# A change to a kernel

A Trainium2 kernel in raw Bass for eight cores. Each change is traced through the code before it is run; then its result is given, and at the end why.

## The reference

~~~python
import math
import jax, jax.numpy as jnp
from jax import lax
import numpy as np
D_MODEL = 1024
BATCH = 32
SEQ = 2048
DEPTH = 1
A_WIDTH = D_MODEL
A_HEADS = 8
A_HEAD_DIM = A_WIDTH // A_HEADS
CHUNK = 128
B_WIDTH = D_MODEL // 2
B_GROUP = 16
B_GROUPS = B_WIDTH // B_GROUP
STATE = 64
DT_MIN = 1e-3
DT_MAX = 1e-1
EPS = 1e-6
IN_COLS = 3 * A_WIDTH + 2 * B_WIDTH + 2 * D_MODEL
SPLITS = (A_WIDTH, 2 * A_WIDTH, 3 * A_WIDTH, 3 * A_WIDTH + B_WIDTH,
          3 * A_WIDTH + 2 * B_WIDTH, 3 * A_WIDTH + 2 * B_WIDTH + D_MODEL)
kernel_name = "hybrid_gmlp_s5_gated_block"
def rmsnorm(x, g):
    xf = x.astype(jnp.float32)
    y = xf * lax.rsqrt(jnp.mean(xf * xf, axis=-1, keepdims=True) + EPS)
    return (y * g.astype(jnp.float32)).astype(x.dtype)
def layernorm(x, g, b):
    xf = x.astype(jnp.float32)
    mu = jnp.mean(xf, axis=-1, keepdims=True)
    xc = xf - mu
    y = xc * lax.rsqrt(jnp.mean(xc * xc, axis=-1, keepdims=True) + EPS)
    return (y * g.astype(jnp.float32) + b.astype(jnp.float32)).astype(x.dtype)
def gmlp_spatial_gating(u, v, ln_g, ln_b, w_s, b_s):
    bsz, seq, _ = v.shape
    v = layernorm(v, ln_g, ln_b)
    vc = v.reshape(bsz, seq // CHUNK, CHUNK, A_HEADS, A_HEAD_DIM)
    causal = jnp.tril(jnp.ones((CHUNK, CHUNK), dtype=bool))
    w = jnp.where(causal[None], w_s, 0)
    mixed = jnp.einsum('hts,bcshd->bcthd', w, vc) + jnp.transpose(b_s)[:, :, None]
    return u * mixed.reshape(bsz, seq, A_WIDTH)
def s5_scan(xb, lam_re, lam_im, log_dt, b_re, b_im, c_re, c_im, d_skip):
    bsz, seq, _ = xb.shape
    f32 = jnp.float32
    u = xb.astype(f32).reshape(bsz, seq, B_GROUPS, B_GROUP)
    dt = jnp.exp(log_dt.astype(f32))[:, None]
    lr = lam_re.astype(f32)
    li = lam_im.astype(f32)
    mag = jnp.exp(lr * dt)
    ab_re = mag * jnp.cos(li * dt)
    ab_im = mag * jnp.sin(li * dt)
    den = lr * lr + li * li
    nr = ab_re - 1.0
    ni = ab_im
    k_re = ((nr * lr + ni * li) / den)[..., None]
    k_im = ((ni * lr - nr * li) / den)[..., None]
    br = b_re.astype(f32)
    bi = b_im.astype(f32)
    bb_re = k_re * br - k_im * bi
    bb_im = k_re * bi + k_im * br
    bu_re = jnp.einsum('gph,bsgh->bsgp', bb_re, u)
    bu_im = jnp.einsum('gph,bsgh->bsgp', bb_im, u)
    a_re = jnp.broadcast_to(ab_re[None, None], (1, seq, B_GROUPS, STATE))
    a_im = jnp.broadcast_to(ab_im[None, None], (1, seq, B_GROUPS, STATE))
    def combine(e1, e2):
        ar1, ai1, br1, bi1 = e1
        ar2, ai2, br2, bi2 = e2
        return (ar1 * ar2 - ai1 * ai2,
                ar1 * ai2 + ai1 * ar2,
                ar2 * br1 - ai2 * bi1 + br2,
                ar2 * bi1 + ai2 * br1 + bi2)
    _, _, h_re, h_im = lax.associative_scan(combine, (a_re, a_im, bu_re, bu_im), axis=1)
    y = (jnp.einsum('ghp,bsgp->bsgh', c_re.astype(f32), h_re)
         - jnp.einsum('ghp,bsgp->bsgh', c_im.astype(f32), h_im))
    y = y.reshape(bsz, seq, B_WIDTH) + d_skip.astype(f32) * xb.astype(f32)
    return y.astype(xb.dtype)
def setup_inputs(seed: int = 0) -> dict:
    key = jax.random.key(seed)
    ks = jax.random.split(key, 24)
    f32 = jnp.float32
    nrm = lambda k, shape, scale: (jax.random.normal(k, shape, f32) * scale)
    n_idx = jnp.arange(STATE, dtype=f32)
    lam_re = -0.5 + nrm(ks[7], (DEPTH, B_GROUPS, STATE), 0.01)
    lam_im = math.pi * n_idx[None, None, :] + nrm(ks[8], (DEPTH, B_GROUPS, STATE), 0.01)
    log_dt = jax.random.uniform(ks[9], (DEPTH, B_GROUPS), f32,
                                math.log(DT_MIN), math.log(DT_MAX))
    b_scale = (B_GROUP ** -0.5) / math.sqrt(2.0)
    c_scale = (STATE ** -0.5)
    return {
        "x": nrm(ks[0], (BATCH, SEQ, D_MODEL), 1.0),
        "norm_gain": 1.0 + nrm(ks[1], (DEPTH, D_MODEL), 0.01),
        "w_in": nrm(ks[2], (DEPTH, D_MODEL, IN_COLS), D_MODEL ** -0.5),
        "a_ln_gain": 1.0 + nrm(ks[3], (DEPTH, A_WIDTH), 0.01),
        "a_ln_bias": nrm(ks[4], (DEPTH, A_WIDTH), 0.01),
        "a_spatial": nrm(ks[5], (DEPTH, A_HEADS, CHUNK, CHUNK), CHUNK ** -0.5),
        "a_spatial_bias": 1.0 + nrm(ks[6], (DEPTH, A_HEADS, CHUNK), 0.1),
        "w_a_down": nrm(ks[10], (DEPTH, A_WIDTH, D_MODEL), A_WIDTH ** -0.5),
        "lambda_re": lam_re,
        "lambda_im": lam_im,
        "log_dt": log_dt,
        "b_re": nrm(ks[11], (DEPTH, B_GROUPS, STATE, B_GROUP), b_scale),
        "b_im": nrm(ks[12], (DEPTH, B_GROUPS, STATE, B_GROUP), b_scale),
        "c_re": nrm(ks[13], (DEPTH, B_GROUPS, B_GROUP, STATE), c_scale),
        "c_im": nrm(ks[14], (DEPTH, B_GROUPS, B_GROUP, STATE), c_scale),
        "d_skip": nrm(ks[15], (DEPTH, B_WIDTH), 1.0),
        "w_glu": nrm(ks[16], (DEPTH, B_WIDTH, 2 * B_WIDTH), B_WIDTH ** -0.5),
        "w_b_down": nrm(ks[17], (DEPTH, B_WIDTH, D_MODEL), B_WIDTH ** -0.5),
        "w_out": nrm(ks[18], (DEPTH, D_MODEL, D_MODEL), D_MODEL ** -0.5),
        "final_gain": 1.0 + nrm(ks[19], (D_MODEL,), 0.01),
    }
def reference(x, norm_gain, w_in, a_ln_gain, a_ln_bias, a_spatial, a_spatial_bias, w_a_down,
              lambda_re, lambda_im, log_dt, b_re, b_im, c_re, c_im, d_skip, w_glu, w_b_down,
              w_out, final_gain):
    h = x
    for l in range(DEPTH):
        xn = rmsnorm(h, norm_gain[l])
        proj = jnp.einsum('bsd,dc->bsc', xn, w_in[l])
        u_a, v_a, z_a, x_b, z_b, g_a, g_b = jnp.split(proj, SPLITS, axis=-1)
        y_a = gmlp_spatial_gating(jax.nn.gelu(u_a), jax.nn.gelu(v_a), a_ln_gain[l], a_ln_bias[l],
                                  a_spatial[l], a_spatial_bias[l])
        y_a = jnp.einsum('bsc,cd->bsd', y_a * jax.nn.silu(z_a), w_a_down[l])
        y_b = s5_scan(x_b, lambda_re[l], lambda_im[l], log_dt[l], b_re[l], b_im[l],
                      c_re[l], c_im[l], d_skip[l])
        glu_p, glu_q = jnp.split(jnp.einsum('bsc,ce->bse', jax.nn.gelu(y_b), w_glu[l]), 2, axis=-1)
        y_b = glu_p * jax.nn.sigmoid(glu_q)
        y_b = jnp.einsum('bsc,cd->bsd', y_b * jax.nn.silu(z_b), w_b_down[l])
        merged = jax.nn.sigmoid(g_a) * y_a + jax.nn.sigmoid(g_b) * y_b
        h = h + jnp.einsum('bsd,de->bse', merged, w_out[l])
    return rmsnorm(h, final_gain)
~~~

## The kernel

This version passes the check below. Parts that the changes do not touch are left out, as marked.

~~~python
import itertools
import numpy as np
from contextlib import ExitStack
import concourse.bass as bass
import concourse.mybir as mybir
from concourse.bass_utils import run_bass_kernel_spmd
F32 = mybir.dt.float32
BF16 = mybir.dt.bfloat16
AF = mybir.ActivationFunctionType
ALU = mybir.AluOpType
NCORES = 8
D = 1024
TOK = 8192
ST = 512
NST = TOK // ST
EPS = 1e-6
NR = 10
NR0 = 6
SEQ_ST = 2048 // ST
L = 4
NB = ST // L
class Buf:
    def __init__(self, name=""):
        self.name = name
        self.writers = []
        self.readers = []
        self.phase_deps = []
        self.sem = None
        self.dma_cnt = 0
class Ins:
    __slots__ = ("eng", "fn", "deps", "signal", "idx", "is_dma", "sembuf", "semval", "cnt")
    def __init__(self, eng, fn, idx, is_dma=False):
        self.eng = eng
        self.fn = fn
        self.deps = []
        self.signal = False
        self.idx = idx
        self.is_dma = is_dma
        self.sembuf = None
        self.semval = 0
        self.cnt = 0
ENGS = ("pe", "act", "dve", "pool", "sp")
class Prog:
    def __init__(self, nc):
        self.nc = nc
        self.streams = {e: [] for e in ENGS}
        self.n = 0
        self.stack = ExitStack()
        self.dmas_since_barrier = []
        self.out_stores = []
    def sbuf(self, name, shape, dtype):
        return self.stack.enter_context(self.nc.sbuf_tensor(name, list(shape), dtype))
    def psum(self, name, shape, dtype=F32):
        return self.stack.enter_context(self.nc.psum_tensor(name, list(shape), dtype))
    def _reduce(self, deps):
        best = {}
        for d in deps:
            key = ("dma", id(d.sembuf)) if d.is_dma else d.eng
            if key not in best or best[key].idx < d.idx:
                best[key] = d
        return list(best.values())
    def op(self, eng, fn, reads=(), writes=(), dma=False, sembuf=None, deps=()):
        ins = Ins(eng, fn, self.n, is_dma=dma)
        self.n += 1
        dl = list(deps)
        for b in reads:
            dl.extend(b.writers)
        for b in writes:
            if b.readers:
                b.phase_deps = self._reduce(b.readers + b.writers)
                b.readers = []
                b.writers = []
            dl.extend(b.phase_deps)
        dl = [d for d in self._reduce(dl) if d is not ins]
        for d in dl:
            d.signal = True
        ins.deps = dl
        for b in reads:
            b.readers.append(ins)
        for b in writes:
            b.writers.append(ins)
        if dma:
            sb = sembuf if sembuf is not None else (writes[0] if writes else reads[0])
            ins.sembuf = sb
            sb.dma_cnt += 1
            ins.semval = 16 * sb.dma_cnt
            self.dmas_since_barrier.append(ins)
        self.streams[eng].append(ins)
        return ins
    def barrier(self):
        last = []
        for e in ENGS:
            for ins in reversed(self.streams[e]):
                if not ins.is_dma and ins.fn is not None:
                    last.append(ins)
                    break
        deps = self._reduce(last + self.dmas_since_barrier)
        self.dmas_since_barrier = []
        for e in ENGS:
            self.op(e, None, deps=deps)
    def finalize(self):
        nc = self.nc
        st = self.stack
        engsem = {e: st.enter_context(nc.semaphore("s_" + e)) for e in ENGS}
        for e in ENGS:
            for ins in self.streams[e]:
                if ins.is_dma and ins.sembuf.sem is None:
                    ins.sembuf.sem = st.enter_context(nc.semaphore("d%d" % ins.idx))
# ... lines 109 to 117 left out
        def run(engname):
            def body(eng):
                waited = {}
                for ins in self.streams[engname]:
                    for d in ins.deps:
# ... lines 123 to 126 left out
                        k = id(sem)
                        if waited.get(k, 0) >= val:
                            continue
                        waited[k] = val
# ... lines 131 to 144 left out
    def close(self):
        self.stack.close()
BLK_U, BLK_V, BLK_ZA, BLK_XB, BLK_ZB, BLK_GA, BLK_GB = 0, 4, 8, 12, 14, 16, 20
BLK_AD, BLK_GLU, BLK_BD, BLK_WO = 24, 28, 32, 36
NBLK = 40
SEQ = ([BLK_XB, BLK_XB + 1] + list(range(BLK_V, BLK_V + 4)) + list(range(BLK_U, BLK_U + 4)) + list(range(BLK_ZA, BLK_ZA + 4))
# ... lines 151 to 154 left out
POS = {b: i for i, b in enumerate(SEQ)}
SPK_A, SPK_B, SPK_C = 214, 512, 512
SPK = SPK_A + SPK_B + SPK_C
def build_program(nst=NST):
    nc = bass.Bass("TRN2", target_bir_lowering=False)
    dt = lambda name, shape, dtype=F32, kind="ExternalInput": nc.dram_tensor(name, list(shape), dtype, kind=kind).ap()
    x_d = dt("x", [TOK, D])
    xT_d = dt("xT", [NST, 128, 8, ST])
    y_d = dt("y", [TOK, D], kind="ExternalOutput")
    wall = dt("wall", [NBLK, 128, 2048])
    spk_d = dt("spk", [128, SPK])
    a_spatial = dt("a_spatial", [128, 8, 128])
    a_sbias = dt("a_spatial_bias", [8, 128])
    final_gain = dt("final_gain", [D])
    wsc = dt("wsc", [NBLK, 128, 2048], BF16, kind="Internal")
    rsd = dt("rsd", [2, 128, 4], kind="Internal")
    P = Prog(nc)
    op = P.op
    WsT = P.sbuf("WsT", [128, 8, 128], BF16)
    TB = P.sbuf("TB", [128, 8, 128], F32)
# ... lines 175 to 177 left out
    EC = P.sbuf("EC", [128, 16, NB + 1], F32)
    ES = P.sbuf("ES", [128, 16, NB + 1], F32)
    RHO = P.sbuf("RHO", [128, 16], F32)
    WS = P.sbuf("WS", [128, 4, L, 2, 128], BF16)
    VV = P.sbuf("VV", [128, 16, L, 2, 32], BF16)
# ... lines 183 to 185 left out
    SM_N = SPK_A + 128 + 288 + 160 + 256
# ... lines 187 to 218 left out
    hsh = P.sbuf("hsh", [128, 16, 2, NB], BF16)
# ... lines 220 to 240 left out
    SCR_N = 6144
# ... lines 242 to 248 left out
    bank = lambda i: psA[:, 512 * i:512 * (i + 1)]
    rr = {"b": 0}
    def next_bank():
        i = rr["b"] % 4
        rr["b"] += 1
        return i
    b_in, b_c, b_wt, b_lg, b_bri = [Buf() for _ in range(5)]
    s5f = s5b[:].rearrange("p i c -> p (i c)")
    gzf = gusz[:].rearrange("p h t -> p (h t)").bitcast(F32)
    hsf = hsh[:].rearrange("p q r c -> p (q r c)").bitcast(F32)
    tgf = tga[:].rearrange("p h t -> p (h t)").bitcast(F32)
    LR, LI, LDT, DS = sm[:, 0:16], sm[:, 16:32], sm[:, 32:48], sm[:, 48:52]
    idf, MB, HM = sm[:, 76:204], sm[:, 204:212], sm[:, 212:214]
    ones = sm[:, SPK_A:SPK_A + 128]
    so = {"o": SPK_A + 128}
    def t16(n=16):
        o = so["o"]
        so["o"] += n
        assert so["o"] <= SM_N
        return sm[:, o:o + n]
    BR, BI, BBR, BBI = [s5f[:, 256 * i:256 * i + 256] for i in range(4)]
    U1, U2, PU1, PU2 = [s5f[:, 256 * i:256 * i + 256] for i in range(4, 8)]
    CTr, CTi = xin[0][:, 0:256], xin[0][:, 256:512]
    BmR, NBmI = xin[1][:, 0:512], xin[1][:, 512:1024]
    Wm = [[a[:, 1024 * i + 512 * r:1024 * i + 512 * r + 512] for r in range(2)] for a in (tgf, hsf) for i in range(2)]
    E1, E2 = ost
    VT1, VT2 = E1[:, 0:256], E1[:, 256:512]
    VP = [[E2[:, 512 * i + 256 * r:512 * i + 256 * r + 256] for r in range(2)] for i in range(2)]
    WT = xq[0].rearrange("p a t -> p (a t)")
    b_wblk = [Buf("wblk%d" % i) for i in range(NBLK)]
    B_a = Buf("s5a")
    def tt(eng, out, a, b, o, reads=(), w=None):
        w = B_a if w is None else w
        op(eng, lambda e: e.tensor_tensor(out=out, in0=a, in1=b, op=o), reads=[w] + list(reads), writes=[w])
    def act(out, in_, func, scale=1.0):
        op("act", lambda e: e.activation(out=out, in_=in_, func=func, scale=scale), reads=[b_in, B_a], writes=[B_a])
    def tsc(out, a, s1, s2, o0, o1):
        op("dve", lambda e: e.tensor_scalar(out=out, in0=a, scalar1=s1, scalar2=s2, op0=o0, op1=o1),
           reads=[b_in, B_a], writes=[B_a])
    DT, X1, MAG, TH, RH, SN, CS, SH, T1, T2, T3, AR, AI, NRr, DEN, RDEN, KR, KI = [t16() for _ in range(18)]
    PWR, PWI = t16(80), t16(80)
    v3 = lambda a: a.rearrange("p (q h) -> p q h", q=16)
    g3 = lambda a: a.rearrange("p (q c) -> p q c", q=16)
    pw = lambda a, n: a[:, 16 * n:16 * n + 16]
    def csquare(c, s):
        tt("dve", T1, c, c, ALU.mult)
        tt("dve", T2, s, s, ALU.mult)
        tt("dve", T3, c, s, ALU.mult)
        tt("dve", c, T1, T2, ALU.subtract)
        tsc(s, T3, 2.0, None, ALU.mult, ALU.bypass)
    def s5_small():
        op("dve", lambda e: e.memset(mhalf[:], -0.5), writes=[b_mh])
        act(DT, LDT, AF.Exp)
        tt("dve", X1, LR, DT, ALU.mult, [b_in])
        tt("dve", TH, LI, DT, ALU.mult, [b_in])
        act(MAG, X1, AF.Exp)
        act(RH, X1, AF.Exp, float(L))
        act(SN, TH, AF.Sin, 1.0 / 16.0)
        act(SH, TH, AF.Sin, 1.0 / 32.0)
        tt("dve", T1, SH, SH, ALU.mult)
        tsc(CS, T1, -2.0, 1.0, ALU.mult, ALU.add)
        for _ in range(4):
            csquare(CS, SN)
        tt("dve", AR, MAG, CS, ALU.mult)
        tt("dve", AI, MAG, SN, ALU.mult)
    B_m = Buf("bm")
    def release(bufs):
        last = [P.streams[e][-1] for e in ("dve", "act", "pool", "pe")]
        for b in bufs:
            b.readers += last
    def quanta_w():
        tsc(NRr, AR, -1.0, None, ALU.add, ALU.bypass)
        tt("dve", T1, LR, LR, ALU.mult)
        tt("dve", T2, LI, LI, ALU.mult)
        tt("dve", DEN, T1, T2, ALU.add)
        op("dve", lambda e: e.reciprocal(out=RDEN, in_=DEN), reads=[B_a], writes=[B_a])
        yield
        tt("dve", T1, NRr, LR, ALU.mult)
        tt("dve", T2, AI, LI, ALU.mult)
        tt("dve", T3, T1, T2, ALU.add)
        tt("dve", KR, T3, RDEN, ALU.mult)
        yield
        tt("dve", T1, AI, LR, ALU.mult)
        tt("dve", T2, NRr, LI, ALU.mult)
        tt("dve", T3, T1, T2, ALU.subtract)
        tt("dve", KI, T3, RDEN, ALU.mult)
        yield
        bq = lambda a, n=16: a.unsqueeze(2).to_broadcast([128, 16, n])
        tt("dve", v3(U1), v3(BR), bq(KR), ALU.mult, [b_bri])
        tt("dve", v3(U2), v3(BI), bq(KI), ALU.mult, [b_bri])
        tt("dve", v3(BBR), v3(U1), v3(U2), ALU.subtract)
        yield
        tt("dve", v3(U1), v3(BI), bq(KR), ALU.mult)
        tt("dve", v3(U2), v3(BR), bq(KI), ALU.mult)
        tt("dve", v3(BBI), v3(U1), v3(U2), ALU.add)
        yield
        op("dve", lambda e: e.memset(pw(PWR, 0), 1.0), writes=[B_a])
        op("dve", lambda e: e.memset(pw(PWI, 0), 0.0), writes=[B_a])
        op("dve", lambda e: e.tensor_copy(out=pw(PWR, 1), in_=AR), reads=[B_a], writes=[B_a])
        op("dve", lambda e: e.tensor_copy(out=pw(PWI, 1), in_=AI), reads=[B_a], writes=[B_a])
        m_ = 1
        while m_ < L:
            r3 = lambda a, lo, n: a[:, 16 * lo:16 * (lo + n)].rearrange("p (n q) -> p n q", n=n)
            br = pw(PWR, m_).unsqueeze(1).to_broadcast([128, m_, 16])
            bi = pw(PWI, m_).unsqueeze(1).to_broadcast([128, m_, 16])
            t1 = U1[:, 0:16 * m_].rearrange("p (n q) -> p n q", n=m_)
            t2 = U2[:, 0:16 * m_].rearrange("p (n q) -> p n q", n=m_)
            tt("dve", t1, r3(PWR, 1, m_), br, ALU.mult)
            tt("dve", t2, r3(PWI, 1, m_), bi, ALU.mult)
            tt("dve", r3(PWR, m_ + 1, m_), t1, t2, ALU.subtract)
            yield
            tt("dve", t1, r3(PWR, 1, m_), bi, ALU.mult)
            tt("dve", t2, r3(PWI, 1, m_), br, ALU.mult)
            tt("dve", r3(PWI, m_ + 1, m_), t1, t2, ALU.add)
            yield
            m_ *= 2
        csquare(CS, SN)
        yield
        csquare(CS, SN)
        yield
        w_calc(0)
        w_calc(1)
        w_calc(2)
        w_calc(3)
        op("dve", lambda e: e.memset(EC[:, :, 0:1], 1.0), writes=[b_ec])
        op("dve", lambda e: e.memset(ES[:, :, 0:1], 0.0), writes=[b_ec])
        op("dve", lambda e: e.tensor_copy(out=EC[:, :, 1:2], in_=CS.unsqueeze(2)), reads=[B_a], writes=[b_ec])
        op("dve", lambda e: e.tensor_copy(out=ES[:, :, 1:2], in_=SN.unsqueeze(2)), reads=[B_a], writes=[b_ec])
        yield
        E13, E23 = g3(E1), g3(E2)
        n = 1
        while n < NB:
            cb = EC[:, :, n:n + 1].to_broadcast([128, 16, n])
            sb = ES[:, :, n:n + 1].to_broadcast([128, 16, n])
            tt("dve", E13[:, :, 0:n], EC[:, :, 1:n + 1], cb, ALU.mult, w=b_ec)
            tt("dve", E23[:, :, 0:n], ES[:, :, 1:n + 1], sb, ALU.mult, w=b_ec)
            if n > 16:
                yield
            tt("dve", EC[:, :, n + 1:2 * n + 1], E13[:, :, 0:n], E23[:, :, 0:n], ALU.subtract, w=b_ec)
            if n >= 16:
                yield
            tt("dve", E13[:, :, 0:n], EC[:, :, 1:n + 1], sb, ALU.mult, w=b_ec)
            if n > 32:
                yield
            tt("dve", E23[:, :, 0:n], ES[:, :, 1:n + 1], cb, ALU.mult, w=b_ec)
            if n > 16:
                yield
            tt("dve", ES[:, :, n + 1:2 * n + 1], E13[:, :, 0:n], E23[:, :, 0:n], ALU.add, w=b_ec)
            n *= 2
            yield
        op("dve", lambda e: e.tensor_copy(out=RHO[:], in_=RH), reads=[B_a], writes=[b_ec])
        yield
        op("dve", lambda e: e.memset(BmR, 0.0), writes=[B_m])
        op("dve", lambda e: e.memset(NBmI, 0.0), writes=[B_m])
        for m in range(2):
            sl = slice(64 * m, 64 * m + 64)
            op("dve", lambda e, m=m, sl=sl: e.tensor_copy(out=g3(BmR)[sl, :, 16 * m:16 * m + 16], in_=v3(BBR)[sl]),
               reads=[B_a, B_m], writes=[B_m])
            op("dve", lambda e, m=m, sl=sl: e.tensor_scalar(out=g3(NBmI)[sl, :, 16 * m:16 * m + 16], in0=v3(BBI)[sl], scalar1=-1.0,
                                                          scalar2=None, op0=ALU.mult, op1=ALU.bypass),
               reads=[B_a, B_m], writes=[B_m])
        yield
    def quanta_v():
        b_vt = Buf("vt")
        b_vp = [Buf("vp0"), Buf("vp1")]
        for b in [b_vt] + b_vp:
            b.readers = list(b_ec.writers)
        kb = {}
        def k_evict(n):
            bk = kb[n]
            for T in range(4):
                i4 = bank(bk)[:, 64 * T:64 * T + 64].rearrange("p (s o) -> p s o", s=4).unsqueeze(2).to_broadcast([128, 4, 2, 16])
                m4 = MB.rearrange("p (s m) -> p s m", s=4).unsqueeze(3).to_broadcast([128, 4, 2, 16])
                v4 = lambda a: a.rearrange("p (s m o) -> p s m o", s=4, m=2)
                if n == 0:
                    KT = VT1[:, 0:128]
                    op("dve", lambda e, i4=i4, m4=m4, KT=KT, v4=v4: e.tensor_tensor(out=v4(KT), in0=i4, in1=m4, op=ALU.mult),
                       reads=[b_bank[bk], b_in], writes=[b_vt])
                    op("dve", lambda e, T=T, KT=KT: e.scalar_tensor_tensor(out=Kc[:, T, 0, :], in0=idf, scalar=DS[:, T:T + 1], in1=KT,
                                                                          op0=ALU.mult, op1=ALU.add), reads=[b_vt, b_in], writes=[b_kc])
                else:
                    op("dve", lambda e, T=T, n=n, i4=i4, m4=m4, v4=v4: e.tensor_tensor(out=v4(Kc[:, T, n, :]), in0=i4, in1=m4, op=ALU.mult),
                       reads=[b_bank[bk], b_in], writes=[b_kc])
        for n in range(L + 1):
            pr = pw(PWR, n).unsqueeze(2).to_broadcast([128, 16, 16])
            pi = pw(PWI, n).unsqueeze(2).to_broadcast([128, 16, 16])
            (VPr, VPi), bv = VP[n % 2], b_vp[n % 2]
            def vtt(out, a, b, o, reads, w):
                op("dve", lambda e: e.tensor_tensor(out=v3(out), in0=v3(a), in1=b, op=o), reads=reads, writes=[w])
            vtt(VT1, CTr, pr, ALU.mult, [b_c, B_a], b_vt)
            vtt(VT2, CTi, pi, ALU.mult, [b_c, B_a], b_vt)
            vtt(VPr, VT1, v3(VT2), ALU.subtract, [b_vt], bv)
            yield
            if n >= 1:
                k_evict(n - 1)
            vtt(VT1, CTr, pi, ALU.mult, [b_c, B_a], b_vt)
            vtt(VT2, CTi, pr, ALU.mult, [b_c, B_a], b_vt)
            vtt(VPi, VT1, v3(VT2), ALU.add, [b_vt], bv)
            yield
            if n >= 1:
                for m in range(2):
                    sl = slice(64 * m, 64 * m + 64)
                    for r in range(2):
                        op("act", lambda e, j=n - 1, m=m, sl=sl, r=r, src=(VPr, VPi)[r]: e.activation(
                            out=VV[sl, :, j, r, 16 * m:16 * m + 16], in_=v3(src)[sl], func=AF.Copy, scale=(1.0, -1.0)[r]),
                           reads=[bv], writes=[b_vv])
            if n < L:
                bk = kb[n] = next_bank()
                for T in range(4):
                    o, o2 = slice(128 * T, 128 * T + 128), slice(64 * T, 64 * T + 64)
                    op("pe", lambda e, o=o, o2=o2, bk=bk, VPr=VPr: e.matmul(bank(bk)[:, o2], lhsT=BmR[:, o], rhs=VPr[:, o2], start=True, stop=False,
                                                                           skip_group_check=True), reads=[B_m, bv], writes=[b_bank[bk]])
                    op("pe", lambda e, o=o, o2=o2, bk=bk, VPi=VPi: e.matmul(bank(bk)[:, o2], lhsT=NBmI[:, o], rhs=VPi[:, o2], start=False, stop=True,
                                                                           skip_group_check=True), reads=[B_m, bv], writes=[b_bank[bk]])
        release(b_ost + b_xin)
    op("pool", lambda e: e.memset(VV[:].rearrange("p q j r c -> p (q j r c)"), 0.0), writes=[b_vv])
    b_pu = Buf("pu")
    b_wm = [Buf("wm%d" % j) for j in range(4)]
    def w_calc(j):
        n = L - 1 - j
        Ws, bw = Wm[j], b_wm[j]
        pr = pw(PWR, n).unsqueeze(2).to_broadcast([128, 16, 16])
        pi = pw(PWI, n).unsqueeze(2).to_broadcast([128, 16, 16])
        def ptt(out, a, b, o, reads, w):
            op("pool", lambda e: e.tensor_tensor(out=out, in0=a, in1=b, op=o), reads=reads, writes=[w])
        for r, (p1, p2, o) in enumerate(((pr, pi, ALU.subtract), (pi, pr, ALU.add))):
            ptt(v3(PU1), v3(BBR), p1, ALU.mult, [B_a], b_pu)
            ptt(v3(PU2), v3(BBI), p2, ALU.mult, [B_a], b_pu)
            ptt(v3(PU1), v3(PU1), v3(PU2), o, [b_pu], b_pu)
            ptt(Ws[r].rearrange("p (q m h) -> p q m h", q=16, m=2), v3(PU1).unsqueeze(2).to_broadcast([128, 16, 2, 16]),
                HM.unsqueeze(1).unsqueeze(3).to_broadcast([128, 16, 2, 16]), ALU.mult, [b_pu, b_in], bw)
    def w_out(j):
        for r in range(2):
            bk = next_bank()
            for T in range(4):
                o = slice(128 * T, 128 * T + 128)
                op("pe", lambda e, r=r, o=o, bk=bk: e.transpose(bank(bk)[:, o], Wm[j][r][:, o], idf), reads=[b_wm[j], b_in],
                   writes=[b_bank[bk]])
            op("act", lambda e, r=r, bk=bk: e.activation(out=WS[:, :, j, r, :], in_=bank(bk).rearrange("p (T c) -> p T c", T=4), func=AF.Copy),
               reads=[b_bank[bk]], writes=[b_ws])
    def w_outs():
        for j in range(L):
            w_out(j)
            yield
        release(b_tga + b_hsh + b_s5t)
    def spatial_setup():
        op("pool", lambda e: e.affine_select(out=WT.rearrange("p (h t) -> p h t", h=8), in_=WT.rearrange("p (h t) -> p h t", h=8),
                                             pattern=[[0, 8], [1, 128]], compare_op=ALU.is_ge, fill=0.0, base=0, channel_multiplier=-1),
           reads=[b_wt], writes=[b_wt, b_xq[0]])
        for (o_, i_) in ((lngc, sm[:, 60:68]), (lnbc, sm[:, 68:76])):
            op("dve", lambda e, o_=o_, i_=i_: e.tensor_scalar(out=o_[:], in0=i_, scalar1=2.0, scalar2=None, op0=ALU.mult, op1=ALU.bypass),
               reads=[b_in], writes=[b_lg])
        yield
        op("act", lambda e: e.activation(out=WsT[:].rearrange("p h t -> p (h t)"), in_=WT, func=AF.Copy), reads=[b_wt, b_xq[0]], writes=[b_wst])
        for hf in range(2):
            bk = next_bank()
            op("pe", lambda e, hf=hf, bk=bk: e.matmul(bank(bk), lhsT=ones, rhs=WT[:, 512 * hf:512 * hf + 512], start=True, stop=True),
               reads=[b_wt, b_xq[0], b_on], writes=[b_bank[bk]])
            for hh in range(4):
                h = 4 * hf + hh
                op("dve", lambda e, h=h, hh=hh, bk=bk: e.tensor_scalar(out=bank(bk)[:, 128 * hh:128 * hh + 128], in0=bank(bk)[:, 128 * hh:128 * hh + 128],
                                                                      scalar1=lnbc[:, h:h + 1], scalar2=None, op0=ALU.mult, op1=ALU.bypass),
                   reads=[b_bank[bk], b_lg], writes=[b_bank[bk]])
            yield
            tbh = TB[:, 4 * hf:4 * hf + 4, :].rearrange("p h t -> p (h t)")
            op("dve", lambda e, bk=bk, tbh=tbh: e.scalar_tensor_tensor(out=tbh, in0=tbh, scalar=2.0, in1=bank(bk), op0=ALU.mult, op1=ALU.add),
               reads=[b_bank[bk], b_fg], writes=[b_tb])
            yield
    pm = {"g": None}
    def pump(n):
        for _ in range(n):
            if pm["g"] is None:
                return
            try:
                next(pm["g"])
            except StopIteration:
                pm["g"] = None
    def flush(g):
        for _ in g:
            pass
    ld = {"next": 0, "done": -1, "st": 0, "cap": 2}
    occ = {}
    stg = [ring_all[:, 6:8, :], ring_all[:, 8:10, :]]
# ... lines 532 to 536 left out
    def stage_loads():
        while ld["st"] < NBLK and ld["st"] < ld["next"] + (3 if ld["st"] < 20 else 2):
            gp = ld["st"]
            i, w = stage_of(gp), width(gp)
            op("sp", lambda e, gp=gp, i=i, w=w: e.dma_start(out=stg[i][:, 0:w], in_=wall[SEQ[gp], :, 0:w]), writes=b_stg[i], dma=True)
            ld["st"] += 1
    def load_block(gp):
        blk, slot, w = SEQ[gp % NBLK], slot_of(gp), width(gp)
        if gp >= NBLK:
            op("sp", lambda e: e.dma_start(out=ring[slot][:, 0:w], in_=wsc[blk, :, 0:w]), reads=[b_wblk[blk]], writes=[b_ring[slot]], dma=True)
            return
        i = stage_of(gp)
        op("act", lambda e: e.activation(out=ring[slot][:, 0:w], in_=stg[i][:, 0:w], func=AF.Copy), reads=b_stg[i], writes=[b_ring[slot]])
        ld["next"] += 1
        stage_loads()
        ld["next"] -= 1
        op("sp", lambda e: e.dma_start(out=wsc[blk, :, 0:w], in_=ring[slot][:, 0:w]), reads=[b_ring[slot]], writes=[b_wblk[blk]], dma=True)
    def advance(cur):
        stage_loads()
        while ld["next"] < nst * NBLK and (ld["next"] <= max(cur, ld["cap"]) if cur < NBLK - 2 else ld["next"] <= cur + NR - 1):
            gp = ld["next"]
            if occ.get(slot_of(gp), -1) > ld["done"]:
                break
            load_block(gp)
            occ[slot_of(gp)] = gp
            ld["next"] += 1
    def need(gp):
        advance(gp)
        assert ld["next"] > gp, (gp, ld)
    def done(gp):
        assert gp == ld["done"] + 1, (gp, ld)
        ld["done"] = gp
        advance(gp + 1)
    statn = {"i": 0}
    def stat_slot():
        i = statn["i"] % 8
        statn["i"] += 1
        return stat[:, 2 * i:2 * i + 1], stat[:, 2 * i + 1:2 * i + 2]
    def x_rows(ap, st, C):
        return ap[st * ST + 128 * C:st * ST + 128 * C + 128, :]
    def square_into(src, b_src, acc, b_acc):
        op("act", lambda e: e.activation(out=junk[:], in_=src, func=AF.Square, accum_out=acc), reads=[b_src], writes=b_tq + [b_acc],
           deps=b_tq[0].writers + b_tq[1].writers)
    def rsqrt_mean(out, acc, b):
        op("pool", lambda e: e.tensor_scalar(out=out, in0=acc, scalar1=1.0 / D, scalar2=EPS, op0=ALU.mult, op1=ALU.add),
           reads=[b], writes=[b])
        n = out.shape[1]
        op("pool", lambda e: e.tensor_tensor(out=out, in0=out, in1=mhalf[:].to_broadcast([128, n]), op=ALU.pow),
           reads=[b, b_mh], writes=[b])
    def x_load(st, C, stats=False):
        src = x_d[st * ST:(st + 1) * ST, :].rearrange("(p c) d -> c p d", c=4)[C] if stats else x_rows(x_d, st, C)
        op("act", lambda e: e.dma_start(out=xin[C][:], in_=src), writes=[b_xin[C]], dma=True)
    def xt_load(st, k2, eng="act"):
        s = k2
        op(eng, lambda e: e.dma_start(out=xq[s][:], in_=xT_d[st, :, 2 * k2:2 * k2 + 2, :]), writes=[b_xq[s]], dma=True)
    def stats_square(st, C):
        square_into(xin[C][:], b_xin[C], ss4[:, C:C + 1], b_ss4)
    def stats_finish(st):
        rsqrt_mean(rs4[:], ss4[:], b_ss4)
        op("pool", lambda e: e.dma_start(out=rsd[st % 2], in_=rs4[:]), reads=[b_ss4], writes=[b_rsd[st % 2]], dma=True)
    def stats_bcast(st):
        op("act", lambda e: e.dma_start(out=rs_bc[:], in_=rsd[st % 2].rearrange("p c -> (p c)").unsqueeze(0).to_broadcast([128, ST])),
           reads=[b_rsd[st % 2]], writes=[b_rsbc], dma=True)
# ... lines 600 to 627 left out
    def xn_scale(st, k):
        s = k // 2
        op("dve", lambda e: e.scalar_tensor_tensor(out=xnT[:, k, :], in0=xq[s][:, k % 2, :], scalar=gain_t[:, k:k + 1], in1=rs_bc[:],
                                                   op0=ALU.mult, op1=ALU.mult),
           reads=[b_xq[s], b_rsbc, b_in], writes=[b_xnT[k]])
    def mm8(bk, lhs, rhs, nk, bufs):
        for k in range(nk):
            op("pe", lambda e, k=k, lt=lhs(k), rt=rhs(k): e.matmul(bank(bk), lhsT=lt, rhs=rt, start=(k == 0), stop=(k == nk - 1)),
               reads=bufs(k), writes=[b_bank[bk]])
    def proj(g0, blk, ct, nk, rhs, rbufs, bk):
        gp = g0 + POS[blk + ct // 2]
        need(gp)
        slot = slot_of(gp)
        o = 128 * (ct % 2)
        mm8(bk, lambda k: ring[slot][:, 256 * k + o:256 * k + o + 128], rhs, nk, lambda k: [b_ring[slot]] + rbufs(k))
        if ct % 2 == 1:
            done(gp)
    xr = lambda k: xnT[:, k, :]
    xb_ = lambda k: [b_xnT[k]]
    def wide(gp0, lhs, sbufs, pb):
        for k in range(8):
            need(gp0 + k // 2)
            slot = slot_of(gp0 + k // 2)
            for hf in range(2):
                o = 1024 * (k % 2) + 512 * hf
                op("pe", lambda e, k=k, slot=slot, o=o, hf=hf: e.matmul(bank(pb + hf), lhsT=lhs(k),
                                                                       rhs=ring[slot][:, o:o + 512], start=(k == 0), stop=(k == 7)),
                   reads=[b_ring[slot]] + sbufs(k), writes=[b_bank[pb + hf]])
    sb = {"b": 0}
    def ws_group(Gs):
        base = sb["b"]
        for G in Gs:
            for ri in range(2):
                for j in range(L):
                    for s in range(4):
                        c0 = 256 * (G % 2) + NB * ri
                        op("pe", lambda e, G=G, s=s, ri=ri, j=j, c0=c0: e.matmul(
                            bank(base + s)[:, c0:c0 + NB], lhsT=WS[32 * s:32 * s + 32, G, j, ri, :],
                            rhs=ub[32 * s:32 * s + 32, G, NB * j:NB * j + NB],
                            start=(j == 0), stop=(j == L - 1), tile_position=(32 * s, 0), skip_group_check=True),
                           reads=[b_ub[G], b_ws], writes=[b_bank[base + s]])
    def s5_unit(G, hf):
        q0 = 4 * G + 2 * hf
        uc = 2 * G + hf
        base = sb["b"]
        src = psA[:, 512 * base:512 * base + 2048].rearrange("p (s g r c) -> p g r s c", s=4, g=2, r=2)[:, G % 2, :, 2 * hf:2 * hf + 2, :]
        sb_bufs = [b_bank[base + 2 * hf], b_bank[base + 2 * hf + 1]]
        bc4 = lambda a: a[:, q0:q0 + 2, 1:NB + 1].unsqueeze(1).to_broadcast([128, 2, 2, NB])
        sl4 = lambda i: s5t[i][:, :, :, 0:NB]
        Ta, bTa = sl4(hf), b_s5t[hf]
        Gt, bGt = sl4(2 + hf), b_s5t[2 + hf]
        Ua, Ub, bUa, bUb = sl4(4), sl4(5), b_s5t[4], b_s5t[5]
        op("dve", lambda e: e.tensor_tensor(out=Ta, in0=src, in1=bc4(EC), op=ALU.mult), reads=sb_bufs + [b_ec], writes=[bTa])
        op("dve", lambda e: e.tensor_tensor(out=src, in0=src, in1=bc4(ES), op=ALU.mult), reads=sb_bufs + [b_ec], writes=sb_bufs)
        op("dve", lambda e: e.tensor_tensor(out=src[:, 1], in0=Ta[:, 0], in1=src[:, 1], op=ALU.add), reads=sb_bufs + [bTa], writes=sb_bufs)
        op("dve", lambda e: e.tensor_tensor(out=src[:, 0], in0=Ta[:, 1], in1=src[:, 0], op=ALU.subtract), reads=sb_bufs + [bTa], writes=sb_bufs)
        for s in range(2):
            for r in range(2):
                q = q0 + s
                op("dve", lambda e, r=r, s=s, q=q: e.tensor_tensor_scan(out=Gt[:, r, s, :], data0=RHO[:, q:q + 1].to_broadcast([128, NB]),
                                                                        data1=src[:, 1 - r, s, :], initial=carry[:, r, q:q + 1],
                                                                        op0=ALU.mult, op1=ALU.add),
                   reads=sb_bufs + [b_ec, b_carry[uc]], writes=[bGt])
        op("pool", lambda e: e.tensor_tensor(out=Ua, in0=Gt, in1=bc4(EC), op=ALU.mult), reads=[bGt, b_ec], writes=[bUa])
        op("pool", lambda e: e.tensor_tensor(out=Ub, in0=Gt, in1=bc4(ES), op=ALU.mult), reads=[bGt, b_ec], writes=[bUb])
        for r, o in ((0, ALU.subtract), (1, ALU.add)):
            op("pool", lambda e, r=r, o=o: e.tensor_tensor(out=hsh[:, q0:q0 + 2, r, 1:NB], in0=Ua[:, r, :, 0:NB - 1], in1=Ub[:, 1 - r, :, 0:NB - 1], op=o),
               reads=[bUa, bUb], writes=[b_hsh[G]])
            op("pool", lambda e, r=r, o=o: e.tensor_tensor(out=carry[:, r, q0:q0 + 2].unsqueeze(2), in0=Ua[:, r, :, NB - 1:NB],
                                                           in1=Ub[:, 1 - r, :, NB - 1:NB], op=o),
               reads=[bUa, bUb], writes=[b_carry[uc]])
    def s5_first():
        op("pool", lambda e: e.tensor_copy(out=hsh[:, :, :, 0], in_=carry[:].rearrange("p r q -> p q r")), reads=b_carry, writes=b_hsh)
    def v_gelu(C):
        src = psA[:, 1024 * C:1024 * C + 1024]
        bb = [b_bank[2 * C], b_bank[2 * C + 1]]
        op("act", lambda e: e.activation(out=src, in_=src, func=AF.Gelu_apprx_tanh), reads=bb, writes=bb)
    def v_stats(C):
        bnst, mv, bmv = P_bn[C], P_mv[C], b_mv[C]
        for hf in range(2):
            op("dve", lambda e, hf=hf: e.bn_stats(out=bnst[:, hf, :], in_=bank(2 * C + hf)), reads=[b_bank[2 * C + hf]], writes=[bmv])
        op("dve", lambda e: e.bn_aggr(out=mv[:, 0:2], in_=bnst[:].rearrange("p a b -> p (a b)")), reads=[bmv], writes=[bmv])
        op("pool", lambda e: e.tensor_scalar(out=mv[:, 2:3], in0=mv[:, 1:2], scalar1=EPS, scalar2=None,
                                             op0=ALU.add, op1=ALU.bypass), reads=[bmv], writes=[bmv])
        op("pool", lambda e: e.tensor_tensor(out=mv[:, 2:3], in0=mv[:, 2:3], in1=mhalf[:], op=ALU.pow),
           reads=[bmv, b_mh], writes=[bmv])
        op("pool", lambda e: e.tensor_scalar(out=mv[:, 3:4], in0=mv[:, 0:1], scalar1=mv[:, 2:3], scalar2=-1.0,
                                             op0=ALU.mult, op1=ALU.mult), reads=[bmv], writes=[bmv])
    def v_norm(C):
        mv = P_mv[C]
        op("act", lambda e: e.activation(out=vn[:, C, :], in_=psA[:, 1024 * C:1024 * C + 1024], func=AF.Identity,
                                         scale=mv[:, 2:3], bias=mv[:, 3:4]),
           reads=[b_bank[2 * C], b_bank[2 * C + 1], b_mv[C]], writes=[b_vn[C]])
    def o_res(C):
        pb = 2 * C
        op("dve", lambda e: e.scalar_tensor_tensor(out=xin[C][:], in0=psA[:, 512 * pb:512 * pb + 1024], scalar=0.25,
                                                   in1=xin[C][:], op0=ALU.mult, op1=ALU.add),
           reads=[b_bank[pb], b_bank[pb + 1], b_xin[C]], writes=[b_xin[C]])
    ors = {}
    def o_square(C):
        ss, rs = stat_slot()
        b = Buf("rs2")
        ors[C] = (rs, b)
        square_into(xin[C][:], b_xin[C], ss, b)
        rsqrt_mean(rs, ss, b)
    b_fgl = Buf("fgl")
    def o_final(st, C):
        s = C % 2
        rs, b = ors[C]
        op("dve", lambda e: e.scalar_tensor_tensor(out=ost[s], in0=xin[C][:], scalar=rs, in1=fg_bc[:], op0=ALU.mult, op1=ALU.mult),
           reads=[b_xin[C], b, b_fgl], writes=[b_ost[s]])
        P.out_stores.append(op("pool", lambda e: e.dma_start(out=x_rows(y_d, st, C), in_=ost[s]), reads=[b_ost[s]], dma=True))
    def tile_evict(kind, ct, bk):
        if kind == "u":
            op("act", lambda e: e.activation(out=gusz[:, ct, :], in_=bank(bk), func=AF.Gelu_apprx_tanh),
               reads=[b_bank[bk]], writes=[b_gusz[ct]])
        elif kind == "za":
            s = ct % 4
            op("act", lambda e: e.activation(out=th[s][:], in_=bank(bk), func=AF.Silu), reads=[b_bank[bk]], writes=[b_th[s]])
            op("dve", lambda e: e.tensor_tensor(out=gusz[:, ct, :], in0=gusz[:, ct, :], in1=th[s][:], op=ALU.mult),
               reads=[b_th[s], b_gusz[ct]], writes=[b_gusz[ct]])
        elif kind == "xb":
            op("dve", lambda e: e.tensor_copy(out=ub[:, ct, :].rearrange("p (j b) -> p j b", j=L),
                                              in_=bank(bk).rearrange("p (b j) -> p j b", j=L)), reads=[b_bank[bk]], writes=[b_ub[ct]])
        elif kind == "zb":
            op("act", lambda e: e.activation(out=szb[:, ct, :], in_=bank(bk), func=AF.Silu), reads=[b_bank[bk]], writes=[b_szb[ct]])
        elif kind in ("ga", "gb"):
            tg, b_tg = gbt(ct) if kind == "gb" else (tga[:, ct, :], b_tga[ct])
            op("act", lambda e: e.activation(out=tg, in_=bank(bk), func=AF.Tanh, scale=0.5),
               reads=[b_bank[bk]], writes=[b_tg])
    KIND = {"u": BLK_U, "za": BLK_ZA, "xb": BLK_XB, "zb": BLK_ZB, "ga": BLK_GA, "gb": BLK_GB}
    gw, gv = quanta_w(), quanta_v()
    op("sp", lambda e: e.dma_start(out=sm[:, 0:SPK_A], in_=spk_d[:, 0:SPK_A]), writes=[b_in], dma=True)
    op("act", lambda e: e.dma_start(out=s5f[:, 0:512], in_=spk_d[:, SPK_A:SPK_A + 512]), writes=[b_bri], dma=True)
    for k2 in range(4):
        xt_load(0, k2, ("act", "sp")[k2 % 2])
    stage_loads()
    op("dve", lambda e: e.memset(ones, 1.0), writes=[b_on])
    s5_small()
    stats_first()
    pm["g"] = gw
    pump(2)
    op("act", lambda e: e.dma_start(out=xin_all[:, 0, 0:512], in_=spk_d[:, SPK_A + 512:SPK]), writes=[b_c], dma=True)
    op("act", lambda e: e.dma_start(out=TB[:].rearrange("p h t -> p (h t)"),
                                    in_=a_sbias.rearrange("h t -> (h t)").unsqueeze(0).to_broadcast([128, D])), writes=[b_fg], dma=True)
    for k in range(8):
        xn_scale(0, k)
    op("act", lambda e: e.dma_start(out=WT.rearrange("p (h t) -> p h t", h=8), in_=a_spatial), reads=[], writes=[b_wt, b_xq[0]], dma=True)
    op("act", lambda e: e.dma_start(out=fg_bc[:], in_=final_gain.unsqueeze(0).to_broadcast([128, D])), writes=[b_fgl], dma=True)
    for st in range(nst):
        g0 = st * NBLK
        nxt = st + 1 < nst
        gp = lambda blk: g0 + POS[blk]
        def xtile(kind, ct, bk):
            proj(g0, KIND[kind], ct, 8, xr, xb_, bk)
            tile_evict(kind, ct, bk)
            if st == 0:
                ld["cap"] = max(ld["cap"], ld["done"] + 3)
                pump({"xb": 3, "u": 3, "za": 2}.get(kind, 0))
        for ct in range(4):
            xtile("xb", ct, 4 + ct)
        if st > 0:
            o_final(st - 1, 2)
            o_final(st - 1, 3)
        if st == 0:
            ld["cap"] = 5
            advance(5)
        for C in range(4):
            wide(gp(BLK_V), lambda k, C=C: xnT[:, k, 128 * C:128 * C + 128], xb_, 2 * C)
            v_gelu(C)
            v_stats(C)
            if st == 0:
                ld["cap"] = min(C + 6, 7)
                advance(5)
                pump(1)
            if C > 0:
                v_norm(C - 1)
        for vb in range(4):
            done(gp(BLK_V) + vb)
        if st % SEQ_ST == 0:
            for uc in range(8):
                op("pool", lambda e, uc=uc: e.memset(carry[:, :, 2 * uc:2 * uc + 2], 0.0), writes=[b_carry[uc]])
        units = [(G, hf) for G in range(4) for hf in range(2)]
        free = (6, 7, 0, 1)
        sb["b"] = 2 if st > 0 else 0
        if st == 0:
            pm["g"] = itertools.chain(spatial_setup(), gw, w_outs(), gv)
            for ct in range(8):
                xtile("u", ct, (4, 5, 4, 5, 6, 7, 4, 5)[ct])
                if ct == 1:
                    v_norm(3)
            for ct in range(8):
                xtile("za", ct, (6, 7, 4, 5)[ct % 4])
            pump(1000)
            s5_first()
            ws_group([0, 1])
            for ct in range(8):
                xtile("ga", ct, 4 + ct % 4)
                if ct < 4:
                    s5_unit(ct // 2, ct % 2)
                if ct == 5:
                    ws_group([2, 3])
                if ct > 5:
                    s5_unit(2, ct - 6)
            for ct in range(4):
                xtile("zb", ct, 4 + ct)
                if ct < 2:
                    s5_unit(3, ct)
        else:
            s5_first()
            for ct in range(8):
                xtile("u", ct, (0, 1, 0, 1, 6, 7, 0, 1)[ct])
                if ct == 1:
                    v_norm(3)
                    ws_group([0, 1])
                    s5_unit(*units[0])
                if ct > 1 and ct % 2 == 1:
                    s5_unit(*units[ct // 2])
                if nxt and ct >= 2 and ct < 6:
                    x_load(st + 1, ct - 2, True)
            for ct in range(8):
                xtile("za", ct, free[ct % 4])
                if ct == 3:
                    ws_group([2, 3])
                if ct >= 3 and ct < 7:
                    s5_unit(*units[ct + 1])
                if ct % 2 == 1 and nxt:
                    stats_square(st + 1, ct // 2)
            if nxt:
                stats_finish(st + 1)
            for ct in range(8):
                xtile("ga", ct, free[ct % 4])
        for h in range(8):
            bk = sb["b"] + h % 4
            for C in range(4):
                op("pe", lambda e, h=h, C=C, bk=bk: e.matmul(bank(bk)[:, 128 * C:128 * C + 128],
                                                            lhsT=vn[:, C, 128 * h:128 * h + 128],
                                                            rhs=WsT[:, h, :], start=(C == 0), stop=(C == 3), skip_group_check=True),
                   reads=[b_vn[C], b_wst], writes=[b_bank[bk]])
            bj = bank(bk).rearrange("p (c t) -> p c t", c=4)
            op("dve", lambda e, h=h, bj=bj: e.scalar_tensor_tensor(
                out=bj, in0=bj, scalar=lngc[:, h:h + 1], in1=TB[:, h, :].unsqueeze(1).to_broadcast([128, 4, 128]),
                op0=ALU.mult, op1=ALU.add),
               reads=[b_bank[bk], b_tb, b_lg], writes=[b_bank[bk]])
            op("dve", lambda e, h=h, bk=bk: e.tensor_tensor(out=gusz[:, h, :], in0=bank(bk), in1=gusz[:, h, :], op=ALU.mult),
               reads=[b_bank[bk], b_gusz[h]], writes=[b_gusz[h]])
            if st > 0:
                if h < 4:
                    xtile("zb", h, free[h])
                else:
                    xtile("gb", h - 4, free[h - 4])
            elif h % 2 == 1:
                xtile("gb", h // 2, 4 + h // 2)
        if st > 0 and nxt:
            stats_bcast(st + 1)
            for k2 in range(4):
                xt_load(st + 1, k2)
        for ct in range(8):
            bk = sb["b"] + ct % 4
            proj(g0, BLK_AD, ct, 8, lambda k: gusz[:, k, :], lambda k: [b_gusz[k]], bk)
            op("dve", lambda e, ct=ct, bk=bk: e.scalar_tensor_tensor(out=yag[:, ct, :], in0=tga[:, ct, :], scalar=1.0,
                                                                    in1=bank(bk), op0=ALU.add, op1=ALU.mult),
               reads=[b_tga[ct], b_bank[bk]], writes=[b_yag[ct]])
            if st == 0:
                ld["cap"] = max(ld["cap"], ld["done"] + 3)
            if st > 0 and ct >= 4:
                x_load(st, ct - 4)
            if st == 0 and ct < 4:
                x_load(1, ct, True)
                xt_load(1, ct)
        for T in range(4):
            bk = T
            for tau in range(L):
                w = NB * (L - tau)
                op("pe", lambda e, T=T, tau=tau, w=w, bk=bk: e.matmul(
                    bank(bk)[:, NB * tau:512], lhsT=Kc[:, T, tau, :], rhs=ub[:, T, 0:w],
                    start=(tau == 0), stop=False, skip_group_check=True),
                   reads=[b_ub[T], b_kc], writes=[b_bank[bk]])
            for j in range(L):
                for ri in range(2):
                    for s in range(4):
                        q = 4 * T + s
                        op("pe", lambda e, s=s, q=q, j=j, ri=ri, bk=bk: e.matmul(
                            bank(bk)[32 * s:32 * s + 32, NB * j:NB * j + NB],
                            lhsT=VV[:, q, j, ri, :], rhs=hsh[:, q, ri, :],
                            start=False, stop=(ri == 1), tile_position=(0, 32 * s), skip_group_check=True),
                           reads=[b_hsh[T], b_vv], writes=[b_bank[bk]])
            op("act", lambda e, T=T, bk=bk: e.activation(out=gy[:, T, :].rearrange("p (b j) -> p b j", j=L),
                                                         in_=bank(bk).rearrange("p (j b) -> p b j", j=L), func=AF.Gelu_apprx_tanh),
               reads=[b_bank[bk]], writes=[b_gy[T]])
            if st == 0:
                stats_square(1, T)
                x_load(0, T)
        for ct in (4, 5):
            xtile("gb", ct, 4 + ct % 4)
        gyr = lambda k: gy[:, k, :]
        gyb = lambda k: [b_gy[k]]
        for ct in range(4):
            s = ct % 2
            gq = gp(BLK_GLU + 2 + ct // 2)
            gp_ = gp(BLK_GLU + ct // 2)
            o = 128 * (ct % 2)
            need(gq)
            need(gp_)
            b1, b2 = ct, 4 + (ct + 2) % 4
            sq_, sp_ = slot_of(gq), slot_of(gp_)
            mm8(b1, lambda k: ring[sq_][:, 256 * k + o:256 * k + o + 128], gyr, 4, lambda k: [b_ring[sq_]] + gyb(k))
            op("act", lambda e, s=s, b1=b1: e.activation(out=th[s][:], in_=bank(b1), func=AF.Tanh, scale=0.5),
               reads=[b_bank[b1]], writes=[b_th[s]])
            mm8(b2, lambda k: ring[sp_][:, 256 * k + o:256 * k + o + 128], gyr, 4, lambda k: [b_ring[sp_]] + gyb(k))
            op("dve", lambda e, s=s, b2=b2: e.scalar_tensor_tensor(out=tq[s], in0=th[s][:], scalar=1.0, in1=bank(b2),
                                                                   op0=ALU.add, op1=ALU.mult),
               reads=[b_th[s], b_bank[b2]], writes=[b_tq[s]])
            op("pool", lambda e, s=s, ct=ct: e.tensor_tensor(out=ybp[:, ct, :], in0=tq[s], in1=szb[:, ct, :], op=ALU.mult),
               reads=[b_tq[s], b_szb[ct]], writes=[b_ybp[ct]])
# ... lines 943 to 979 left out
_CACHE = {}
# ... lines 981 to 1033 left out
~~~

## The check

Each version is built for the chip and then run in the instruction-level simulator with its race detector on. The run must end, and the outputs must be finite and agree with the reference within bounds. A version can fail by a data race, a semaphore race, a deadlock, NaN or inf, wrong values, a read of memory that it has not written, or a refusal by the build. The simulator fills memory that was never written with NaN and refuses most reads of bytes that still belong to an earlier tile. The race detector takes semaphore waits and drains, with what follows from them, as order. Queue order serves between TensorE's matmuls and transposes, except in the row-tile case below; on another engine it does not order a compute instruction's write after an earlier compute instruction's read, whatever the distance. It also counts as data races, when nothing orders them, two engines on one PSUM bank and 32-partition quadrant, reads included; two matmuls from different row tiles of one tiling mode into one bank and quadrant; and two Pool instructions in which different Q7 cores both read or both write the same 16 partitions, the cores being counted from each operand's start partition. A wait on an engine's compute instruction covers its earlier compute instructions. Most reads of SBUF or PSUM bytes last written under another tensor's name are refused, padding included.

## Change 1, to the kernel above

~~~diff
--- before.py
+++ after.py
@@ -366,10 +366,6 @@
         yield
         csquare(CS, SN)
         yield
-        w_calc(0)
-        w_calc(1)
-        w_calc(2)
-        w_calc(3)
         op("dve", lambda e: e.memset(EC[:, :, 0:1], 1.0), writes=[b_ec])
         op("dve", lambda e: e.memset(ES[:, :, 0:1], 0.0), writes=[b_ec])
         op("dve", lambda e: e.tensor_copy(out=EC[:, :, 1:2], in_=CS.unsqueeze(2)), reads=[B_a], writes=[b_ec])
@@ -783,7 +779,7 @@
             tile_evict(kind, ct, bk)
             if st == 0:
                 ld["cap"] = max(ld["cap"], ld["done"] + 3)
-                pump({"xb": 3, "u": 3, "za": 2}.get(kind, 0))
+                pump({"xb": 3, "u": 2, "za": 2}.get(kind, 0))
         for ct in range(4):
             xtile("xb", ct, 4 + ct)
         if st > 0:
@@ -811,7 +807,11 @@
         free = (6, 7, 0, 1)
         sb["b"] = 2 if st > 0 else 0
         if st == 0:
-            pm["g"] = itertools.chain(spatial_setup(), gw, w_outs(), gv)
+            gs = spatial_setup()
+            next(gs)
+            for j in range(L):
+                w_calc(j)
+            pm["g"] = itertools.chain(gs, gw, gv, w_outs())
             for ct in range(8):
                 xtile("u", ct, (4, 5, 4, 5, 6, 7, 4, 5)[ct])
                 if ct == 1:
~~~

### Trace

1. Hunks in order.
- Hunk 1 drops the four `w_calc(j)` calls from `quanta_w`. These are Pool ops on PU1/PU2 (in s5f) and Wm (in tga and hsh), reading BBR/BBI, PWR/PWI and HM.
- Hunk 2 lowers the "u" pump from 3 to 2.
- Hunk 3 runs the first quantum of `spatial_setup()`, then `w_calc(0..3)`. It chains `gs, gw, gv, w_outs()`, where it was spatial, gw, w_outs, gv. The banks are 0..3 from `next_bank`.

2. Are the inputs of `w_calc` emitted at its new place? Before it come `pump(2)`, four xb tiles at 3 and four V trips at 1, which is 18 nexts. The quanta of gw are DEN 1, KR 2, KI 3, BBR 4, BBI 5, powers m_=1 at 6-7, m_=2 at 8-9, and csquare at 10 and 11. EC init is 12, n=1,2,4,8 are 13-16 and n=16 is 17-18. So PWR 0..4 and BBR/BBI are in the stream. n=L-1-j spans 3..0. Each `tt` without `w=b_ec` reads and writes B_a, so its writers hold the last csquare op, and the Pool op waits on that DVE instruction, which covers the earlier ones.

3. Does anything overwrite those inputs between the old and new place? From quantum 12 on, gw writes EC, ES, E1, E2, RHO, BmR and NBmI. U1, U2 and the powers stay untouched, and no write to B_a follows. Nothing is lost by reading later.

4. PU1/PU2 reuse on Pool: the third `ptt` reads b_pu, the fourth reads it into Wm, and the next r's first write finds both as readers, so phase_deps holds them. The second write gets the same phase_deps. This chain is unchanged by the move.

5. Wm sits in tga and hsh. Which printed op touches these before `w_outs`? The ga tiles and `s5_first` come after `pump(1000)`; u and za write gusz and th. The transposes read `b_wm[j]`, so PE waits for Pool. `stats_first` is left out; `w_calc` still comes after it in program order.

6. Release after the reorder. gv ends with `release(b_ost + b_xin)`. The last DVE op is at or past the VPi add, the last ACT op is a VV copy, the last PE op is at or past the n=3 K matmuls, and the last Pool op is in `w_calc(3)`. All readers of xin[0], xin[1], E1 and E2 are covered. `w_outs` does not touch those. It then releases tga, hsh and s5t with the last transposes, the last WS copy and `w_calc(3)`, and BBR's DVE readers precede. `s5_first`, the ga evictions and `s5_unit` then wait through phase_deps.

7. Does gv depend on having run after `w_outs`? The Pool memset of VV writes b_vv, and the ACT copies in gv write b_vv with `reads=[bv]`. With no reader of b_vv, phase_deps is empty, so the tracker gives no memset-to-copy edge. The old order supplied one: ACT's WS eviction waited for a transpose, which waited for Pool's `w_calc`. That path is gone. Is another left?

8. `v_norm(C)` on ACT reads `b_mv[C]`, last written by Pool's `tensor_scalar` in `v_stats`. `v_norm(0..2)` are issued in the V loop and `v_norm(3)` at u ct=1. The VV memset is earlier on Pool, and a wait on a Pool instruction covers it. The WsT activation also waits for `affine_select` through b_wt. Both precede every VV copy on ACT, so the suspected write-write race is closed.

9. gv's start: `b.readers = list(b_ec.writers)` runs on its first next, after gw is exhausted, so it still holds the RHO copy. E1/E2 pass to VT/VP in order.

10. Banks: spatial takes 0 and 1; gv takes 2,3,0,1 with `k_evict(n-1)` on DVE; `w_outs` starts at 2 and takes eight. Each PE write finds the DVE or ACT readers in b_bank. The u and za tiles stay in 4..7, and `v_norm(3)` precedes the u tiles in 6 and 7. `ws_group` on 0..3 waits for the last WS evictions.

11. `next(gs)` issues `affine_select` one tile earlier. It reads b_wt, so it waits for the WT DMA, and `release` is not involved. The two lngc/lnbc ops read b_in. Pool queue: v_stats, carry memsets, affine_select, 32 `w_calc` ops. Those need only earlier DVE, ACT or Pool work or a DMA, so no cycle forms. The body of `run` is partly left out; the emitted dependencies suffice.

12. Pump count: u at 2 only delays quanta, and `pump(1000)` drains the chain before `s5_first` and `ws_group`. EC, WS, VV, Kc and TB are all emitted before their readers. All Pool operands start at partition 0 and lie in SBUF.

13. The riskiest new order is the VV copy before `w_outs`, which loses its old path to the Pool memset; `v_norm`'s read of `b_mv[C]` closes it. No other gap was found, so the forecast is a pass.

Verdict before the run: it passes the check (chance of passing: 90 in 100).

### Result

The version passed the check. It also gave the right result on a Trainium2 chip.

## Why change 1 passed

A near version produced NaN or inf:

~~~text
NonfiniteError: hsh has 1 nan elements, 0.006103515625%
~~~

From that version to this one:

~~~diff
--- before.py
+++ after.py
@@ -810,5 +810,4 @@
             gs = spatial_setup()
             next(gs)
-            s5_first()
             for j in range(L):
                 w_calc(j)
@@ -821,4 +820,5 @@
                 xtile("za", ct, (6, 7, 4, 5)[ct % 4])
             pump(1000)
+            s5_first()
             ws_group([0, 1])
             for ct in range(8):
~~~

`Wm[2]` and `Wm[3]` are fp32 views of `hsh` through `hsf`, but `w_calc` records its writes on `b_wm`, never on `b_hsh`. The tracker therefore cannot relate them to `s5_first`. The code decides the case: column 0 of `hsh` must be written after the last use of `Wm`. Here the pumps of the za tiles exhaust `w_outs` first, with `pump(1000)` as a backstop, and `release(b_tga + b_hsh + b_s5t)` puts the last PE, ACT, DVE and Pool instructions into the readers of `b_hsh`, so `s5_first` waits for the transposes.

The near version called `s5_first()` before the `w_calc` loop. Pool wrote the carry into `hsh[:, :, :, 0]`, then overwrote it with fp32 products. `s5_unit` refills only `1:NB`, so column 0 kept halves of fp32 words. Column 0 has an even bf16 index, so it most likely holds the low half, whose bits can form a bf16 NaN. The message names `hsh` with 1 NaN in 0.006103515625%, which is 1 of 16384, the size of one `hsh[:, q, ri, :]` operand.

The VV copies lost their old path through `w_outs` to the Pool memset. The Pool writer of `b_mv[C]`, awaited by `v_norm`, covers it.

The trace in hindsight. The forecast was right. Step 5 decided it: it sees that `Wm` lies in tga and hsh and that `s5_first` comes after `pump(1000)`; step 6 adds the release that orders it after the last transposes. Neither says what an earlier `s5_first` would do. Recounted: 18 nexts, quanta 12 to 18, 32 `w_calc` ops, eight banks for `w_outs`. Step 12 is false on one point: `pump(1000)` drains nothing. From the u tiles on, the chain has 29 quanta left (4 in `gs`, 11 in `gw`, 10 in `gv`, 4 in `w_outs`), and the u and za tiles pump 32 times, so the chain ends at the seventh za tile. The order before `s5_first` holds all the same. Step 10's bank numbers assume that the left-out `stats_first` takes no bank; step 11 leans on the partly left-out `run`. The pass settles the doubt on the VV memset in steps 7 and 8, and the chip result agrees.

To carry over. When setup work that uses a live buffer as scratch under another tracking name is moved, list every write to that buffer's real name and check that each still comes after the last scratch read and its release.
